# A change to a kernel

A Trainium2 kernel in raw Bass. Each change is traced through the code before it is run; then its result is given, and at the end why.

## The inputs

From the reference program:

~~~python
D_MODEL = 2048
BATCH = 1
SEQ = 256
DEPTH = 1
GRID_W = 64
CTX_LEN = 256
N_MIXERS = 2
S5_GROUP = 16
S5_GROUPS = D_MODEL // S5_GROUP
S5_STATE = 64
S5_DT_MIN = 0.001
S5_DT_MAX = 0.1
HG_HEADS = 16
HG_DK = D_MODEL // HG_HEADS
HG_DV = D_MODEL // HG_HEADS
HG_CHUNK = 32
MLP_HIDDEN = 4 * D_MODEL
NORM_EPS = 1e-6
DEPTH_2 = 2
CONV_DIM = D_MODEL // 2
CONV_GROUPS = 8
CONV_GROUP_DIM = CONV_DIM // CONV_GROUPS
CONV_WIDTH = 31
CONV_PAD = (CONV_WIDTH - 1) // 2
SGU_DIM = D_MODEL // 2
SGU_HEADS = 8
SGU_HEAD_DIM = SGU_DIM // SGU_HEADS
CHUNK = 128
IN_DIM = 2 * CONV_DIM + 2 * SGU_DIM
MIX_DIM = CONV_DIM + SGU_DIM
FNET_GROUPS = 8
FNET_GROUP_DIM = D_MODEL // FNET_GROUPS
D_FF = ((8 * D_MODEL + 3 * 256 - 1) // (3 * 256)) * 256
N_EVEN = (DEPTH_2 + 1) // 2
N_ODD = DEPTH_2 // 2
RMS_EPS = 1e-6
LN_EPS = 1e-5
_first_inputs = second_inputs
_narrow_inputs = second_inputs
_drawn_inputs = setup_inputs
def setup_inputs(seed=0):
    out = dict(first_inputs(seed))
    for name, value in second_inputs(seed + 1).items():
        if name != "x":
            out[name + "_2"] = value
    return out
def setup_inputs(seed=0):
    import zlib
    import numpy as np
    out = dict(_drawn_inputs(seed))
    spreads = {}
    factors = {}
    for name, (base, spread) in spreads.items():
        noise = np.random.default_rng([zlib.crc32(name.encode()), seed]).standard_normal(out[name].shape)
        drawn = base * np.exp(spread * noise) if base else spread * noise
        out[name] = __import__('jax').numpy.asarray(drawn.astype(out[name].dtype))
    for name, factor in factors.items():
        out[name] = (out[name] * factor).astype(out[name].dtype)
    return out
~~~

## The kernel

This version passes the check below. Parts that the changes do not touch are left out, as marked.

~~~python
from contextlib import ExitStack
import numpy as np
import concourse.bass as bass
from concourse import mybir
F32 = mybir.dt.float32
F32R = mybir.dt.float32r
I32 = mybir.dt.int32
ALU = mybir.AluOpType
ACT = mybir.ActivationFunctionType
AX = mybir.AxisListType
P = 128
D = 2048
KT = D // P
TOK = 256
# ... lines 15 to 21 left out
UK, UN = 4, 512
SLOTS = 4
NT = UN // P
# ... lines 25 to 57 left out
    def __init__(self, eng, sem, base=0):
        self.eng, self.sem, self.n, self.base = eng, sem, 0, base
# ... lines 60 to 64 left out
def two_layer_kernel(nc, a, out):
    ctx = ExitStack()
    with ctx:
# ... lines 68 to 83 left out
        xin = whole("xin", [P, KT, 2 * TOK], F32R)
# ... lines 85 to 160 left out
        w_hi = gm("w_hi", [P, SLOTS, UK * UN], F32R)
        w_lo = gm("w_lo", [P, SLOTS, UK * UN], F32R)
        hid_at = gm.at
        hid = gm("hid", [P, KT, 2 * TOK], F32R)
        y_at = gm.at
        y = gm("y", [P, KT, TOK])
        xr = gm("xr", [P, KT, TOK])
        tmp = gm("tmp", [P, 2, NT, TOK])
# ... lines 169 to 188 left out
        dft_c = dft[:, 0:4 * HALF].rearrange("p (a b) -> p a b", a=4)
        dft_t = dft[:, 4 * HALF:4 * HALF + 2 * TOK].rearrange("p (a b) -> p a b", a=2)
        dft_sign = dft[:, 4 * HALF + 2 * TOK:4 * HALF + 2 * TOK + 1]
# ... lines 192 to 197 stand in the diff
        w_mod = a["w_mod"][0].rearrange("(k p) n -> p k n", p=P)
        c_view = [a["s5_c_re"][0].rearrange("d (k g) h p -> k (g h) d p", g=GT),
                  a["s5_c_im"][0].rearrange("d (k g) h p -> k (g h) d p", g=GT)]
# ... lines 201 to 211 left out
        for v in par_src:
            n, done = v.shape[0], 0
# ... lines 214 to 245 left out
        FF = a["ffn_w_gate_2"].shape[2]
        FULL = FF // (KT * P)
        REST = FF % (KT * P) // UN
        MLP_PARTS = a["w_mlp_in"].shape[2] // (KT * P)
# ... lines 250 to 256 left out
        GLU, MLP = (0, 0), (32, 8)
        AB_IN = (MLP[0] + 32 * MLP_PARTS, MLP[1] + 8 * MLP_PARTS)
        AB_OUT = (AB_IN[0] + 32, AB_IN[1] + 8)
        FFN0 = (AB_OUT[0] + 16, AB_OUT[1] + 4)
        FFN_UNITS, FFN_BLOCKS = 48 * FULL + 8 * REST + 4 * REST, 12 * FULL + 2 * REST + 4
        FNET = (FFN0[0] + FFN_UNITS, FFN0[1] + FFN_BLOCKS)
# ... lines 263 to 285 stand in the diff
            def __init__(self, n, block, post, gain, shift, sq, to_xin):
                self.n, self.block, self.post, self.gain, self.shift = n, block, post, gain, shift
                self.sq, self.to_xin = sq, to_xin
                self.xn = NCK * [0, 1, 3, 5].index(n)
                self.x0 = X_SEAM.get(n)
        def pcol(name, off=0):
            return lambda k: par[:, cols[name] + off + k:cols[name] + off + k + 1]
        SEAMS = [
            Seam(0, MLP[1], lambda k: coef[:, k:k + 1], lambda k: coef[:, KT + k:KT + k + 1],
# ... lines 295 to 299 left out
        SEAMS = {s.n: s for s in SEAMS}
        RAW_GAIN = {2: pcol("ffn_g"), 4: pcol("ffn_g", KT)}
        def GEMM_SP(sp):
            def unit(u, slot, src, k, col, early=None):
                if early is not None and early < SLOTS:
                    sp.wait_ge(ada_unit, ADA_UNITS - SLOTS + early + 1)
                else:
                    sp.wait_ge(lo_ready, u - (SLOTS - 1))
                sp.dma_start(raw[:, slot, :, :], src[:, ds(k * UK, UK), ds(col, UN)]).then_inc(raw_ready[slot], 16)
# ... lines 309 to 333 left out
            sp.wait_ge(conv_in_ready, 1)
            sp.wait_ge(conv_in2_ready, 1)
# ... lines 336 to 339 left out
            def ffn(l, base):
                with sp.Fori(0, FULL) as q:
                    with sp.Fori(0, 4) as i:
                        block_(48 * q + (8 * i + base), w_gate[l], q * (4 * UN) + i * UN)
                        block_(48 * q + (8 * i + (base + 4)), w_up[l], q * (4 * UN) + i * UN)
                    with sp.Fori(0, 4) as i:
                        block_(48 * q + (4 * i + (base + 32)), w_down[l], i * UN, q * 4)
                b2 = base + 48 * FULL
                with sp.Fori(0, REST) as i:
                    block_(8 * i + b2, w_gate[l], i * UN + FULL * 4 * UN)
                    block_(8 * i + (b2 + 4), w_up[l], i * UN + FULL * 4 * UN)
                b3 = b2 + 8 * REST
                for v in range(4 * REST):
# ... lines 353 to 359 stand in the diff
            ffn(1, FFN1[0])
            for t in range(4):
                dh, th = divmod(t, 2)
# ... lines 363 to 366 left out
        def GEMM_PE(pe):
            def block_(u, blk, half, operand, ready=None, units=4, slot0=0, between=None):
                if not isinstance(blk, int):
                    pe.wait_ge(folded, blk + (-1))
                elif blk > 1:
                    pe.wait_ge(folded, blk - 1)
                for k in range(units):
                    slot = (slot0 + k) % SLOTS
                    if ready is not None:
                        ready(k)
                    pe.wait_ge(lo_ready, u + (k + 1))
# ... lines 378 to 387 stand in the diff
            def xin_from(base):
                return lambda k: pe.wait_ge(xin_ready, base + k + 1)
            def hid_from(part):
                return lambda k: pe.wait_ge(hid_ready, part + (k + 2))
            def seam(s):
                pe.wait_ge(folded, s.block - 1)
                if s.post:
                    for c in range(NCK):
                        pe.wait_ge(y_sq, NCK * s.n + c + 1)
# ... lines 397 to 399 left out
                for c in range(NCK):
                    pe.wait_ge(x_sq, NCK * s.n + c + 1)
# ... lines 402 to 404 left out
            def mixer():
                pe.wait_ge(folded, AB_OUT[1])
# ... lines 407 to 409 left out
                ins.then_inc(ws_tr, 1)
                pe.wait_ge(conv_dve, (8 - CONV_POOL) * W_CONV)
                pe.wait_ge(conv_pool, CONV_POOL * W_CONV)
# ... lines 413 to 419 stand in the diff
                pe.wait_ge(conv_sqd, 1)
                for k in range(8):
                    ins = pe.matmul(ps[k // 2][:, k % 2 * TOK:(k % 2 + 1) * TOK], ones, conv_sq[:, k, :], start=True, stop=True)
                ins.then_inc(conv_var, 1)
                pe.wait_ge(v_sqd, 1)
                for k in range(8):
                    ins = pe.matmul(ps[7][:, 0:TOK], ones, tmp[:, k // 4, k % 4, :], start=(k == 0), stop=(k == 7))
                ins.then_inc(v_var, 1)
                pe.wait_ge(v_out, 1)
                pe.wait_ge(conv_ms, 1)
# ... lines 430 to 432 left out
                ins.then_inc(v_tr, 1)
# ... lines 434 to 474 left out
            def ffn(base, n, hid0):
                u0, b0 = base
                def sum_of_squares():
                    pe.wait_ge(x_red, n)
                    for part in range(2):
                        ins = pe.matmul(ps[4][:, 0:TOK], ones, conv_tmp[:, part, :], start=(part == 0), stop=(part == 1))
                    ins.then_inc(x_sum, 1)
                def gate_up(u, blk):
                    block_(u, blk, 0, hid)
                    block_(u + 4, blk + 1, 1, hid)
                def down(q):
                    with pe.Fori(0, 2) as i:
                        for j in range(2):
                            block_(48 * q + (8 * i + (u0 + 32 + 4 * j)), 12 * q + (2 * i + (b0 + 8 + j)), j, xin,
                                   hid_from(4 * q + hid0))
                block_(u0, b0, 0, hid, xin_from(X_SEAM[n]), between=sum_of_squares)
                pe.wait_ge(x_ms, n + 1)
                block_(u0 + 4, b0 + 1, 1, hid)
                with pe.Fori(1, 4) as i:
                    gate_up(8 * i + u0, 2 * i + b0)
                down(0)
                with pe.Fori(1, FULL) as q:
                    with pe.Fori(0, 4) as i:
                        gate_up(48 * q + (8 * i + u0), 12 * q + (2 * i + b0))
                    down(q)
                u1, b1 = u0 + 48 * FULL, b0 + 12 * FULL
                with pe.Fori(0, REST) as i:
                    gate_up(8 * i + u1, 2 * i + b1)
                u2, b2 = u1 + 8 * REST, b1 + 2 * REST
                for c in range(4):
                    block_(u2 + REST * c, b2 + c, c % 2, xin, hid_from(hid0 + 4 * FULL), REST, REST * c % SLOTS)
# ... lines 506 to 548 left out
            for t in range(4):
                dh, th = divmod(t, 2)
                for k in range(8):
                    pe.wait_ge(xn_ready, SEAMS[5].xn + 2 * dh + k // 4 + 1)
                    ins = pe.transpose(ps[2 * t + k // 4][:, k % 4 * P:(k % 4 + 1) * P], hf[:, 8 * dh + k, th * P:(th + 1) * P], ident)
                ins.then_inc(final_tr, 1)
        def first_high_parts(act, slots):
            for slot in slots:
                act.wait_ge(raw_ready[slot], 16 * (ADA_UNITS // SLOTS + 1))
                act.activation(w_hi[:, slot, :], raw[:, slot, :, :].rearrange("p k n -> p (k n)"), ACT.Copy).then_inc(hi_ready, 1)
        def first_low_parts(dve, slots):
            for slot in slots:
                dve.wait_ge(hi_ready, slot + 1)
                dve.tensor_tensor(w_lo[:, slot, :], raw[:, slot, :, :].rearrange("p k n -> p (k n)"),
                                  w_hi[:, slot, :].bitcast(F32), ALU.subtract).then_inc(lo_ready, 1)
        def GEMM_ACT(act):
            def split_unit(u, slot, dma, early=False):
                act.wait_ge(raw_ready[slot], dma)
                if not early:
                    act.wait_ge(pe_unit, u - (SLOTS - 1))
                act.activation(w_hi[:, slot, :], raw[:, slot, :, :].rearrange("p k n -> p (k n)"), ACT.Copy).then_inc(hi_ready, 1)
            ADA_DMA = ADA_UNITS // SLOTS
            def split(grp, early=False, slots=range(SLOTS)):
                for slot in slots:
                    split_unit(4 * grp + slot, slot, 16 * grp + 16 * (ADA_DMA + 1), early)
# ... lines 574 to 580 stand in the diff
                for c in range(0 if s.to_xin else REST, NCK):
                    square_x(s, c)
                act.wait_ge(x_ms, s.n + 1)
                act.activation(rs[:, 1, :], rs[:, 1, :], ACT.Sqrt).then_inc(x_root, 1)
                if s.to_xin:
                    for c in range(NCK):
                        act.wait_ge(xn_ready, s.xn + c + 1)
                        if s.shift:
                            for k in range(CH * c, CH * (c + 1)):
                                ins = act.activation(hf[:, k, :], hf[:, k, :], ACT.Identity, bias=s.shift(k))
# ... lines 591 to 630 stand in the diff
                    square_x(s, c)
                if s.n != 5:
                    split(g2 + REST, slots=(0, 1))
                square_x(s, REST - 1)
                if s.n != 5:
                    split(g2 + REST, slots=(2, 3))
            def copy_x(b):
                act.wait_ge(x_rows_tr, b + 1)
                act.activation(xr[:, 8 * b:8 * b + 8, :].rearrange("p k t -> p (k t)"),
                               acc[:, 4 * (1 - b):4 * (1 - b) + 4, :].rearrange("p b n -> p (b n)"), ACT.Copy).then_inc(x_turned, 1)
            act.wait_ge(z_lo, KT)
            act.wait_ge(ada_done, 1)
            for i in range(4):
                for g in (2 * i + 1, 2 * i + 2):
# ... lines 645 to 678 stand in the diff
            act.activation(conv_sq[:, :, :], z[:, 0:8, :], ACT.Square).then_inc(conv_sqd, 1)
            act.wait_ge(v_centred, 1)
            act.activation(tmp[:, :, :, :].rearrange("p a b t -> p (a b) t"), z[:, 24:32, :], ACT.Square).then_inc(v_sqd, 1)
            act.wait_ge(v_ms, 1)
            act.activation(rs[:, 0, :], rs[:, 0, :], ACT.Sqrt).then_inc(v_root, 1)
            act.wait_ge(conv_ms, 1)
            act.activation(conv_sq[:, :, :], conv_sq[:, :, :], ACT.Sqrt).then_inc(conv_root, 1)
            act.wait_ge(v_tr, 1)
            act.activation(vt[:, :, :, :].rearrange("p n h c -> p (n h c)"), acc[:, 0:4, :].rearrange("p b n -> p (b n)"), ACT.Copy).then_inc(v_sb, 1)
            act.wait_ge(conv_normed, 1)
            for c in range(2):
                for k in range(CH * c, CH * (c + 1)):
                    ins = act.activation(z[:, k, :], z[:, k, :], ACT.Silu, bias=par[:, cols["cln_b"] + k:cols["cln_b"] + k + 1],
                                         scale=par[:, cols["cln_g"] + k:cols["cln_g"] + k + 1])
                ins.then_inc(conv_out, 1)
            for c in range(2):
                act.wait_ge(conv_out, c + 1)
                act.activation(xin[:, CH * c:CH * (c + 1), 0:TOK], z[:, CH * c:CH * (c + 1), :], ACT.Copy).then_inc(xin_hi, 1)
# ... lines 697 to 704 stand in the diff
                    act.wait_ge(f1_done, g + 1)
                    if g >= 2:
                        act.wait_ge(f2_done, g - 1)
                    src, dst = ps[2 * (g % 2)], tmp[:, g % 2, 0:2, :]
                    act.activation(dst[:, :, 0:HALF], src.rearrange("p (a t) -> p a t", a=2)[:, :, 0:HALF], ACT.Copy)
                    act.activation(dst[:, 0, HALF:TOK], src[:, P - 1:0:-1], ACT.Copy)
                    act.activation(dst[:, 1, HALF:TOK], src[:, TOK + P - 1:TOK:-1], ACT.Identity, scale=dft_sign).then_inc(f1_sb, 1)
# ... lines 712 to 719 stand in the diff
                act.activation(out_rows[:, t, :], acc[:, 2 * t:2 * t + 2, :].rearrange("p b n -> p (b n)"), ACT.Copy).then_inc(final_sb, 1)
        def GEMM_DVE(dve):
            MUL, ADD, SUB = ALU.mult, ALU.add, ALU.subtract
            def split(grp, slots=range(SLOTS)):
                for slot in slots:
# ... lines 725 to 734 stand in the diff
                return dve.tensor_tensor(dst[:, k, TOK:2 * TOK], src, dst[:, k, 0:TOK].bitcast(F32), SUB).then_inc(done, 1)
            def rsqrt(n, src, part, ms, root, done, width, eps):
                dve.tensor_scalar(rs[:, part, :], src, 1.0 / width, eps, MUL, ADD).then_inc(ms, 1)
                dve.wait_ge(root, n)
                dve.reciprocal(rs[:, part, :], rs[:, part, :]).then_inc(done, 1)
                dve.wait_ge(done, n)
            def seam(s):
                n = s.n
                if s.post:
                    dve.wait_ge(y_sum, n + 1)
                    rsqrt(n + 1, ps[0][:, 0:TOK], 0, y_ms, y_root, y_rs, D, EPS)
                    for c in range(NCK):
# ... lines 747 to 749 left out
                        dve.wait_ge(y_normed, NCK * n + c + 1)
                        dve.tensor_tensor(xr[:, chunk(c), :], xr[:, chunk(c), :], y[:, chunk(c), :], ADD).then_inc(x_new, 1)
                dve.wait_ge(x_sum, n + 1)
                rsqrt(n + 1, ps[1][:, 0:TOK], 1, x_ms, x_root, x_rs, D, EPS)
                for c in range(NCK + 1):
                    if c < NCK:
                        for k in range(CH * c, CH * (c + 1)):
                            ins = dve.scalar_tensor_tensor(hf[:, k, :], xr[:, k, :], s.gain(k), rs[:, 1, :], MUL, MUL)
                        ins.then_inc(xn_ready, 1)
# ... lines 759 to 761 left out
            def fourier(s):
# ... lines 763 to 765 left out
                def even_odd(c):
                    for k in range(CH * c, CH * (c + 1)):
                        ins = dve.scalar_tensor_tensor(hf[:, k, :], xr[:, k, :], s.gain(k), rs[:, 1, :], MUL, MUL)
                    ins.then_inc(xn_ready, 1)
                    dve.wait_ge(xn_ready, SEAMS[3].xn + c + 1)
                    low, high = hf[:, chunk(c), 1:P], hf[:, chunk(c), TOK - 1:P:-1]
                    dve.tensor_tensor(odd[:, chunk(c), 1:P], low, high, SUB).then_inc(f_odd, 1)
# ... lines 773 to 777 left out
                for g in range(8):
                    dve.wait_ge(f_hi, g + 1)
                    rest(xin, ps[4 + g % 2].rearrange("p (k t) -> p k t", k=2), slice(2 * g, 2 * g + 2), f_lo)
                    if g == 0:
                        even_odd(3)
            def hidden(n, c, half, dst):
                dve.wait_ge(hid_hi, n + 1)
                rest(dst, tmp[:, half], chunk(c), hid_ready)
            def join_raw(n, units, blk, bias):
# ... lines 787 to 801 stand in the diff
                    for k in range(CH * c, CH * (c + 1)):
                        ins = dve.scalar_tensor_tensor(hid[:, k, TOK:2 * TOK], xr[:, k, :], gain(k), hid[:, k, 0:TOK].bitcast(F32), MUL, SUB)
                    ins.then_inc(xin_ready, 1)
                    if c >= NCK - 2:
                        part = slice(0, CH * (NCK - 1)) if c == NCK - 2 else chunk(c)
                        dve.wait_ge(x_sq, NCK * n + c + 1)
# ... lines 808 to 852 stand in the diff
                    upto = REST * (c + 2) if c < 3 else REST * 4
                    for v in range(ahead, min(upto, REST * 4)):
                        split(g2 + v // SLOTS, [v % SLOTS])
# ... lines 856 to 864 stand in the diff
            dve.tensor_tensor(coef[:, 0:KT], ada[:, 0:KT], par[:, cols["mix_post"]:cols["mix_post"] + KT], MUL).then_inc(y_added, 1)
            dve.tensor_tensor(coef[:, 2 * KT:3 * KT], ada[:, 3 * KT:4 * KT], par[:, cols["mlp_post"]:cols["mlp_post"] + KT], MUL).then_inc(hid_ready, 1)
            dve.scalar_tensor_tensor(coef[:, KT:2 * KT], ada[:, 2 * KT:3 * KT], 1.0, par[:, cols["mlp_pre"]:cols["mlp_pre"] + KT],
                                     ADD, MUL).then_inc(coef_ready, 1)
            with dve.Fori(0, 4) as i:
                split(2 * i + 1)
# ... lines 871 to 878 stand in the diff
            seam(SEAMS[0])
            G = MLP[0] // 4
            with dve.Fori(0, MLP_PARTS) as q:
                with dve.Fori(0, 2) as i:
# ... lines 883 to 900 stand in the diff
                if first == 0:
                    for k in tiles:
                        dve.tensor_scalar(z[:, k, :], conv_in[:, k, 0:TOK], par[:, cols["dw_w"] + k:cols["dw_w"] + k + 1],
                                          par[:, cols["dw_b"] + k:cols["dw_b"] + k + 1], MUL, ADD).then_inc(conv_dve, 1)
                    first = 1
                before = (4 - CONV_POOL) * W_CONV if tiles[0] > CONV_POOL else 0
                with dve.Fori(first, last) as w:
                    for n, k in enumerate(tiles):
                        x, c = conv_in[:, k, ds(w, TOK)], par[:, ds(8 * w + (cols["dw_w"] + k), 1)]
                        dve.wait_ge(conv_dve, len(tiles) * w + (before + n + 1 - len(tiles)))
# ... lines 911 to 919 stand in the diff
                    convolve(first_half, 0, 16)
                if j == 3:
                    convolve(first_half, 16, W_CONV)
                if j == 4:
                    dve.wait_ge(gate_sig, 2)
                    dve.tensor_tensor(conv_in[:, 4:8, PAD:PAD + TOK], z[:, 4:8, :], z[:, 12:16, :], MUL).then_inc(conv_in2_ready, 1)
                    dve.wait_ge(conv_in2_ready, 1)
                if j >= 4:
                    convolve(second_half, 7 * (j - 4), min(7 * (j - 3), 26))
            convolve(second_half, 26, W_CONV)
            zc, zu, zv = z[:, 0:8, :], z[:, 16:24, :], z[:, 24:32, :]
            flat = "p k t -> p (k t)"
            lower = acc[:, 0:4, :].rearrange("p b n -> p (b n)")
            def wide(v):
                return v.unsqueeze(1).broadcast_to([P, 8, TOK])
            dve.wait_ge(conv_mean, 1)
            dve.scalar_tensor_tensor(zc.rearrange(flat), lower, -1.0 / P, zc.rearrange(flat), MUL, ADD).then_inc(conv_centred, 1)
            dve.wait_ge(v_mean, 1)
            dve.tensor_scalar(rs[:, 1, :], ps[4][:, 0:TOK], 1.0 / (8 * P), None, MUL).then_inc(v_mu, 1)
            dve.wait_ge(v_mu, 1)
            dve.tensor_tensor(zv, zv, wide(rs[:, 1, :]), SUB).then_inc(v_centred, 1)
            dve.wait_ge(conv_var, 1)
            dve.tensor_scalar(conv_sq[:, :, :].rearrange(flat), lower, 1.0 / P, LN_EPS, MUL, ADD).then_inc(conv_ms, 1)
            dve.wait_ge(v_var, 1)
            rsqrt(1, ps[7][:, 0:TOK], 0, v_ms, v_root, v_rs, 8 * P, LN_EPS)
            dve.tensor_tensor(zv, zv, wide(rs[:, 0, :]), MUL).then_inc(v_scaled, 1)
            dve.wait_ge(v_scaled, 1)
# ... lines 947 to 949 left out
            ins.then_inc(v_out, 1)
            dve.wait_ge(conv_root, 1)
            dve.reciprocal(conv_sq[:, :, :], conv_sq[:, :, :]).then_inc(conv_rs, 1)
            dve.wait_ge(conv_rs, 1)
            dve.tensor_tensor(zc, zc, conv_sq[:, :, :], MUL).then_inc(conv_normed, 1)
            for c in range(2):
                dve.wait_ge(mixed, c + 1)
                dve.tensor_tensor(z[:, 16 + CH * c:16 + CH * (c + 1), :].rearrange(flat), z[:, 16 + CH * c:16 + CH * (c + 1), :].rearrange(flat),
                                  acc[:, 4 + 2 * c:6 + 2 * c, :].rearrange("p b n -> p (b n)"), MUL).then_inc(gated, 1)
            for c in range(4):
# ... lines 960 to 970 stand in the diff
            pool.wait_ge(x_new, NCK)
            pool.memset(yflat, 0.0).then_inc(y_zero, 1)
            pool.wait_ge(x_new, 2 * NCK)
            pool.memset(conv_in[:, :, 0:PAD], 0.0)
            pool.memset(conv_in[:, :, PAD + TOK:], 0.0).then_inc(pad_zero, 1)
            pool.wait_ge(gate_sig, 1)
            pool.tensor_tensor(conv_in[:, 0:4, PAD:PAD + TOK], z[:, 0:4, :], z[:, 8:12, :], ALU.mult).then_inc(conv_in_ready, 1)
            pool.wait_ge(pad_zero, 1)
            pool.wait_ge(conv_in_ready, 1)
            step = 0
            for w in range(W_CONV):
                for k in range(CONV_POOL):
                    x, c = conv_in[:, k, w:w + TOK], par[:, cols["dw_w"] + 8 * w + k:cols["dw_w"] + 8 * w + k + 1]
                    if w == 0:
                        pool.tensor_scalar(z[:, k, :], x, c, par[:, cols["dw_b"] + k:cols["dw_b"] + k + 1],
                                           ALU.mult, ALU.add).then_inc(conv_pool, 1)
                    else:
                        pool.wait_ge(conv_pool, step - 1)
                        pool.tensor_scalar(conv_tmp[:, step % 2, :], x, c, None, ALU.mult).then_inc(conv_mul, 1)
# ... lines 990 to 998 stand in the diff
        BLOCK_COL = {MOD[b][v]: (1 - v) * D + b * UN for b in range(4) for v in range(2)}
        BLOCK_COL.update({m: 2 * D + n * UN for n, m in enumerate(ADA)})
        def ada_units(queue, m, units=range(UK)):
            col = BLOCK_COL[m]
            for k in units:
                if m:
                    queue.wait_ge(ada_unit, 4 * m + (k - 3))
                queue.dma_start(raw[:, k, :, :], w_mod[:, k * UK:(k + 1) * UK, col:col + UN]).then_inc(raw_ready[k], 16)
        @block.sync
        def _(sp):
# ... lines 1009 to 1017 left out
            def load_xs(half):
                for s in range(2):
                    sp.dma_start(xs[s * NCH:(s + 1) * NCH, :, :], xch[s][:, 4 * half:4 * half + 4, :]).then_inc(xs_in, 16)
# ... lines 1021 to 1064 left out
        def _(pe):
# ... lines 1066 to 1077 left out
            def select_b(n):
                ri, d = n % 2, n // 2
                for h in range(GRP):
                    bank = ps[3 + 2 * (n % 2) + h // 8]
# ... lines 1082 to 1772 left out
~~~

## The check

Each version is built for the chip and then run in the instruction-level simulator with its race detector on. The run must end, and the outputs must be finite and agree with the reference within bounds. A version can fail by a data race, a semaphore race, a deadlock, NaN or inf, wrong values, a read of memory that it has not written, or a refusal by the build. The simulator fills memory that was never written with NaN and refuses most reads of bytes that still belong to an earlier tile.

## Change 1, to the kernel above

~~~diff
--- before.py
+++ after.py
@@ -192,6 +192,7 @@
         odd = Region(hid_at + 16 * KB, hid_at + 24 * KB)("odd", [P, KT, P])
         acc = ctx.enter_context(nc.psum_tensor("acc", [P, 8, 512], F32))
         ps = [acc[:, i, :] for i in range(8)]
+        sums = [acc[:, 4 * h:4 * h + 4, 0:TOK] for h in range(2)]
         r_dram = nc.dram_tensor("r_scratch", [2, GT, GRP, 15 * GRP], F32, kind="Internal").ap()
         x2, ctx2 = a["x"][0], a["ctx"][0]
         xch = [ctx2.rearrange("(c j) d -> c j d", j=L), x2.rearrange("(c j) d -> c j d", j=L)]
@@ -263,23 +264,21 @@
         FFN1 = (FNET[0] + 16, FNET[1] + 4)
         UNITS, BLOCKS = FFN1[0] + FFN_UNITS, FFN1[1] + FFN_BLOCKS
         HID0, HID1 = 4 * MLP_PARTS, 4 * MLP_PARTS + 4 * FULL + REST
-        Y_MLP, Y_FFN0 = 1 + 4, 1 + 4 + 4 * MLP_PARTS
-        Y_FFN1 = Y_FFN0 + 4 * (FULL + 1)
         CH = 4
         NCK = KT // CH
         X_SEAM = {0: 0, 1: NCK, 2: 3 * NCK, 4: 4 * NCK}
         X_MIX = 2 * NCK
-        (hi_ready, lo_ready, pe_unit, x_turned, folded, gate_act, h_ready, hid_hi, hid_ready, y_added, y_zero, x_rows_in,
+        (hi_ready, lo_ready, pe_unit, x_turned, folded, gate_act, relu_done, hid_hi, hid_ready, y_added, y_zero, x_rows_in,
          x_rows_tr, coef_ready, xin_hi, xin_ready, y_sq, y_sum, y_ms, y_root, y_rs, y_normed, x_new, x_sq, x_sum,
          x_ms, x_root, x_rs, xn_ready, xn_shifted, gate_sig, pad_zero, conv_in_ready, conv_in2_ready, conv_dve,
          conv_pool, conv_mul, conv_mean, conv_centred, conv_sqd, conv_var, conv_ms, conv_root, conv_rs, conv_normed,
-         conv_out, u_gelu, v_gelu, v_mean, v_mu, v_centred, v_sqd, v_var, v_ms, v_root, v_rs, v_scaled, v_out, v_tr,
+         conv_out, v_mean, v_mu, v_centred, v_sqd, v_var, v_ms, v_root, v_rs, v_scaled, v_out, v_tr,
          v_sb, sgu_in, ws_tr, ws_sb, mixed, gated, dft_in, f1_done, f1_sb, f2_done, f_hi, f_lo, f_odd, f_even, final_tr, final_sb,
          x_red, scaled, out_done) = (sem(n) for n in """
-            hi_ready lo_ready pe_unit x_turned folded gate_act h_ready hid_hi hid_ready y_added y_zero x_rows_in x_rows_tr
+            hi_ready lo_ready pe_unit x_turned folded gate_act relu_done hid_hi hid_ready y_added y_zero x_rows_in x_rows_tr
             coef_ready xin_hi xin_ready y_sq y_sum y_ms y_root y_rs y_normed x_new x_sq x_sum x_ms x_root x_rs
             xn_ready xn_shifted gate_sig pad_zero conv_in_ready conv_in2_ready conv_dve conv_pool conv_mul conv_mean
-            conv_centred conv_sqd conv_var conv_ms conv_root conv_rs conv_normed conv_out u_gelu v_gelu v_mean v_mu
+            conv_centred conv_sqd conv_var conv_ms conv_root conv_rs conv_normed conv_out v_mean v_mu
             v_centred v_sqd v_var v_ms v_root v_rs v_scaled v_out v_tr v_sb sgu_in ws_tr ws_sb mixed gated dft_in
             f1_done f1_sb f2_done f_hi f_lo f_odd f_even final_tr final_sb x_red scaled out_done""".split())
         class Seam:
@@ -353,7 +352,7 @@
                     unit(b3 + v, v % SLOTS, w_down[l], 4 * FULL + v % REST, v // REST * UN)
             ffn(0, FFN0[0])
             block_(FNET[0], w_fnet, 0)
-            sp.wait_ge(x_new, 4 * NCK)
+            sp.wait_ge(x_rs, 3)
             sp.dma_start(dft[:, :], a["c_dft"]).then_inc(dft_in, 16)
             with sp.Fori(1, 4) as i:
                 block_(4 * i + FNET[0], w_fnet, i * UN)
@@ -378,10 +377,10 @@
                     for q in range(UK):
                         for n in range(NT):
                             w = slice(q * UN + n * P, q * UN + (n + 1) * P)
-                            bank, kt = ps[4 * half + n], UK * k + q
-                            pe.matmul(bank, w_hi[:, slot, w], operand[:, kt, :], start=(kt == 0), stop=False)
-                            ins = pe.matmul(bank[:, 0:TOK], w_lo[:, slot, w], operand[:, kt, 0:TOK],
-                                            start=False, stop=(kt == UK * units - 1))
+                            o, kt = ps[4 * half + n][:, 0:TOK], UK * k + q
+                            pe.matmul(o, w_hi[:, slot, w], operand[:, kt, 0:TOK], start=(kt == 0), stop=False)
+                            pe.matmul(o, w_hi[:, slot, w], operand[:, kt, TOK:2 * TOK], start=False, stop=False)
+                            ins = pe.matmul(o, w_lo[:, slot, w], operand[:, kt, 0:TOK], start=False, stop=(kt == UK * units - 1))
                     ins.then_inc(pe_unit, 1)
                     if between is not None and k == 1:
                         between()
@@ -413,7 +412,6 @@
                 for k in range(8):
                     ins = pe.matmul(ps[k // 2][:, k % 2 * TOK:(k % 2 + 1) * TOK], ones, z[:, k, :], start=True, stop=True)
                 ins.then_inc(conv_mean, 1)
-                pe.wait_ge(v_gelu, 1)
                 for k in range(8):
                     ins = pe.matmul(ps[4][:, 0:TOK], ones, z[:, 24 + k, :], start=(k == 0), stop=(k == 7))
                 ins.then_inc(v_mean, 1)
@@ -574,7 +572,7 @@
             def seam(s):
                 if s.post:
                     for c in range(NCK):
-                        act.wait_ge(y_added, (Y_MLP, Y_FFN0)[s.n] - NCK + c + 1)
+                        act.wait_ge(*((y_added, c + 2) if s.n == 0 else (folded, s.block - NCK + c + 1)))
                         act.activation(s.sq[:, CH * c:CH * (c + 1), :], y[:, CH * c:CH * (c + 1), :], ACT.Square).then_inc(y_sq, 1)
                     act.wait_ge(y_ms, s.n + 1)
                     act.activation(rs[:, 0, :], rs[:, 0, :], ACT.Sqrt).then_inc(y_root, 1)
@@ -591,40 +589,40 @@
                             ins.then_inc(xn_shifted, 1)
                             act.wait_ge(xn_shifted, c + 1)
                         act.activation(xin[:, CH * c:CH * (c + 1), 0:TOK], hf[:, CH * c:CH * (c + 1), :], ACT.Copy).then_inc(xin_hi, 1)
-            def join_raw(n, grp):
+            def join_raw(n, grp, blk):
                 gain, k0 = RAW_GAIN[n], X_SEAM[n]
                 for c in range(NCK):
                     split(grp + 1 + c)
-                    act.wait_ge(x_new, NCK * n + c + 1)
+                    act.wait_ge(folded, blk + c + 1)
                     for k in range(CH * c, CH * (c + 1)):
                         ins = act.activation(hid[:, k, 0:TOK], xr[:, k, :], ACT.Identity, scale=gain(k))
                     ins.then_inc(xin_hi, 1)
                     act.activation(y[:, CH * c:CH * (c + 1), :], xr[:, CH * c:CH * (c + 1), :], ACT.Square).then_inc(x_sq, 1)
                 act.wait_ge(x_ms, n + 1)
                 act.activation(rs[:, 1, :], rs[:, 1, :], ACT.Sqrt).then_inc(x_root, 1)
-            def hidden(n, chunk, half, dst):
-                act.wait_ge(h_ready, n + 1)
+            def hidden(blk, chunk, half, dst):
+                act.wait_ge(folded, blk + 1)
                 act.activation(dst[:, ds(CH * chunk, CH) if not isinstance(chunk, int) else slice(CH * chunk, CH * (chunk + 1)), 0:TOK],
                                tmp[:, half], ACT.Copy).then_inc(hid_hi, 1)
             def square_x(s, c):
-                act.wait_ge(x_new, NCK * s.n + c + 1)
+                act.wait_ge(*((x_new, NCK * s.n + c + 1) if s.post else (folded, s.block - NCK + c + 1)))
                 act.activation(s.sq[:, CH * c:CH * (c + 1), :], xr[:, CH * c:CH * (c + 1), :], ACT.Square).then_inc(x_sq, 1)
-            def ffn(base, s, hid0):
-                g0, scaled0 = base[0] // 4, 2 * (hid0 - HID0)
-                def gate_up(grp, nth, n, chunk):
+            def ffn(base, s):
+                g0, b0 = base[0] // 4, base[1]
+                def gate_up(grp, blk, chunk):
                     split(grp + 1)
-                    act.wait_ge(scaled, nth + 1)
+                    act.wait_ge(folded, blk + 1)
                     act.activation(tmp[:, 0], tmp[:, 0], ACT.Silu).then_inc(gate_act, 1)
                     split(grp + 2)
-                    hidden(n, chunk, 1, xin)
+                    hidden(blk + 1, chunk, 1, xin)
                 with act.Fori(0, FULL) as q:
                     with act.Fori(0, 4) as i:
-                        gate_up(12 * q + (2 * i + g0), 8 * q + (2 * i + scaled0), 4 * q + (i + hid0), i)
+                        gate_up(12 * q + (2 * i + g0), 12 * q + (2 * i + b0), i)
                     with act.Fori(0, 4) as i:
                         split(12 * q + (i + (g0 + 9)))
-                g1, s1, h1 = g0 + 12 * FULL, scaled0 + 8 * FULL, hid0 + 4 * FULL
+                g1, b1 = g0 + 12 * FULL, b0 + 12 * FULL
                 with act.Fori(0, REST) as i:
-                    gate_up(2 * i + g1, 2 * i + s1, i + h1, i)
+                    gate_up(2 * i + g1, 2 * i + b1, i)
                 g2 = g1 + 2 * REST
                 for c in range(REST - 1):
                     split(g2 + 1 + c)
@@ -645,34 +643,35 @@
                     split(g, slots=(0, 1))
                     if g in (3, 4):
                         copy_x(g - 3)
-                    split(g, slots=(2, 3))
-                act.wait_ge(folded, 2 * i + 2)
-                act.activation(tmp[:, 1], tmp[:, 1], ACT.Sigmoid).then_inc(gate_act, 1)
+                    split(g, slots=(2,))
+                    if g == 2 * i + 2:
+                        act.wait_ge(pe_unit, 4 * g)
+                        act.wait_ge(folded, 2 * i + 1)
+                        act.wait_ge(y_added, i + 1)
+                        act.activation(tmp[:, 1], sums[1], ACT.Sigmoid).then_inc(folded, 1)
+                    split(g, slots=(3,))
             seam(SEAMS[0])
             G = MLP[0] // 4
             with act.Fori(0, MLP_PARTS) as q:
                 with act.Fori(0, 2) as i:
                     for j in range(2):
                         split(8 * q + (2 * i + (G + 1 + j)))
-                        hidden(4 * q + (2 * i + j), 2 * i + j, j, hid)
+                        act.wait_ge(pe_unit, 32 * q + (8 * i + (MLP[0] + 4 * j + 4)))
+                        act.wait_ge(hid_ready, 4 * q + (2 * i + (j + 1)))
+                        act.activation(tmp[:, j], sums[j], ACT.Relu).then_inc(relu_done, 1)
+                        hidden(8 * q + (2 * i + (MLP[1] + j)), 2 * i + j, j, hid)
                 with act.Fori(0, 4) as i:
                     split(8 * q + (i + (G + 5)))
             seam(SEAMS[1])
             G = AB_IN[0] // 4
-            for half in range(2):
-                split(G + 1 + 2 * half)
-                split(G + 2 + 2 * half)
-                act.wait_ge(folded, AB_IN[1] + 2 * half + 2)
-                gate = z[:, 8 + 4 * half:12 + 4 * half, :]
-                act.activation(gate, gate, ACT.Sigmoid).then_inc(gate_sig, 1)
-            with act.Fori(0, 2) as i:
-                split(i + (G + 5))
-            act.wait_ge(folded, AB_IN[1] + 6)
-            act.activation(z[:, 16:24, :], z[:, 16:24, :], ACT.Gelu).then_inc(u_gelu, 1)
-            with act.Fori(0, 2) as i:
-                split(i + (G + 7))
-            act.wait_ge(folded, AB_IN[1] + 8)
-            act.activation(z[:, 24:32, :], z[:, 24:32, :], ACT.Gelu).then_inc(v_gelu, 1)
+            for j in range(8):
+                split(G + 1 + j)
+                if j in (0, 2):
+                    continue
+                place, func = {1: (8, ACT.Sigmoid), 3: (12, ACT.Sigmoid)}.get(j, (4 * j, ACT.Gelu))
+                act.wait_ge(pe_unit, AB_IN[0] + 4 * j + 4)
+                act.wait_ge(folded, AB_IN[1] + j)
+                act.activation(z[:, place:place + 4, :], sums[j % 2], func).then_inc(folded, 1)
             act.wait_ge(ws_tr, 1)
             act.activation(wst[:, :, :], acc[:, 5:7, :].rearrange("p b (h q) -> p (b h) q", q=P), ACT.Copy).then_inc(ws_sb, 1)
             act.wait_ge(conv_centred, 1)
@@ -697,8 +696,8 @@
             for c in range(2):
                 act.wait_ge(gated, c + 1)
                 act.activation(xin[:, CH * (c + 2):CH * (c + 3), 0:TOK], z[:, 16 + CH * c:16 + CH * (c + 1), :], ACT.Copy).then_inc(xin_hi, 1)
-            join_raw(2, AB_OUT[0] // 4)
-            ffn(FFN0, SEAMS[3], HID0)
+            join_raw(2, AB_OUT[0] // 4, AB_OUT[1])
+            ffn(FFN0, SEAMS[3])
             seam(SEAMS[3])
             for g in range(9):
                 if g < 8:
@@ -712,8 +711,8 @@
                 if g:
                     act.wait_ge(f2_done, g)
                     act.activation(xin[:, 2 * g - 2:2 * g, 0:TOK], ps[4 + (g - 1) % 2].rearrange("p (k t) -> p k t", k=2), ACT.Copy).then_inc(f_hi, 1)
-            join_raw(4, FNET[0] // 4)
-            ffn(FFN1, SEAMS[5], HID1)
+            join_raw(4, FNET[0] // 4, FNET[1])
+            ffn(FFN1, SEAMS[5])
             seam(SEAMS[5])
             for t in range(4):
                 act.wait_ge(final_tr, t + 1)
@@ -725,10 +724,13 @@
                     dve.wait_ge(hi_ready, 4 * grp + (slot + 1))
                     dve.tensor_tensor(w_lo[:, slot, :], raw[:, slot, :, :].rearrange("p k n -> p (k n)"),
                                       w_hi[:, slot, :].bitcast(F32), SUB).then_inc(lo_ready, 1)
-            def fold(units_done, half, dst, done=None):
+            def fold(units_done, half, dst):
                 dve.wait_ge(pe_unit, units_done)
-                dve.tensor_reduce(dst, acc[:, 4 * half:4 * half + 4, :].rearrange("p a (t b) -> p a b t", t=2),
-                                  AX.X, ADD).then_inc(folded, 1)
+                dve.tensor_copy(dst, sums[half]).then_inc(folded, 1)
+            def fold_into(units_done, blk, half, dst):
+                dve.wait_ge(pe_unit, units_done)
+                dve.wait_ge(folded, blk)
+                dve.tensor_tensor(dst, dst, sums[half], ADD).then_inc(folded, 1)
             def chunk(c):
                 return slice(CH * c, CH * (c + 1)) if isinstance(c, int) else ds(CH * c, CH)
             def rest(dst, src, k, done):
@@ -787,15 +789,14 @@
                 gain, grp = RAW_GAIN[n], units // 4
                 for c in range(NCK):
                     split(grp + 1 + c, range(SLOTS if c < NCK - 1 else SLOTS - 1))
-                    dve.wait_ge(x_new, NCK * n + c)
-                    fold(units + 4 * c + 4, c % 2, tmp[:, c % 2])
-                    dve.wait_ge(folded, blk + c + 1)
                     if bias:
+                        dve.wait_ge(pe_unit, units + 4 * c + 4)
+                        dve.wait_ge(folded, blk + c)
                         for k in range(CH * c, CH * (c + 1)):
-                            ins = dve.scalar_tensor_tensor(xr[:, k, :], tmp[:, c % 2, k % CH, :], bias(k), xr[:, k, :], ADD, ADD)
-                        ins.then_inc(x_new, 1)
+                            ins = dve.scalar_tensor_tensor(xr[:, k, :], sums[c % 2][:, k % CH, :], bias(k), xr[:, k, :], ADD, ADD)
+                        ins.then_inc(folded, 1)
                     else:
-                        dve.tensor_tensor(xr[:, chunk(c), :], xr[:, chunk(c), :], tmp[:, c % 2], ADD).then_inc(x_new, 1)
+                        fold_into(units + 4 * c + 4, blk + c, c % 2, xr[:, chunk(c), :])
                     if c == NCK - 1:
                         split(grp + NCK, [SLOTS - 1])
                     dve.wait_ge(xin_hi, X_SEAM[n] + c + 1)
@@ -808,45 +809,34 @@
                         dve.tensor_reduce(conv_tmp[:, c - (NCK - 2), :], y[:, part, :].rearrange("p k t -> p t k"), AX.X, ADD).then_inc(x_red, 1)
                 dve.wait_ge(x_sum, n + 1)
                 rsqrt(n + 1, ps[4][:, 0:TOK], 1, x_ms, x_root, x_rs, D, EPS)
-            def add_to_y(units, blk, half, c, n, hidden_before):
-                dve.wait_ge(hid_ready, hidden_before)
-                dve.wait_ge(y_added, n)
-                fold(units, half, tmp[:, half])
-                dve.wait_ge(folded, blk + 1)
-                dve.tensor_tensor(y[:, chunk(c), :], y[:, chunk(c), :], tmp[:, half], ADD).then_inc(y_added, 1)
-            def ffn(base, s, hid0, gate0, y0, zeros):
+            def ffn(base, s, hid0, gate0):
                 u0, b0 = base
-                g0, scaled0 = u0 // 4, 2 * (hid0 - HID0)
+                g0 = u0 // 4
                 rstd = rs[:, 1, :].unsqueeze(1).broadcast_to([P, NT, TOK])
-                def gate_up(grp, blk, nth, n, gate, c, added):
+                def gate_up(grp, blk, n, gate, c):
                     split(grp + 1)
-                    dve.wait_ge(y_added, added)
                     dve.wait_ge(hid_ready, n + 1)
-                    fold(4 * grp + 4, 0, tmp[:, 0])
-                    dve.wait_ge(folded, blk + 1)
+                    dve.wait_ge(pe_unit, 4 * grp + 4)
+                    dve.wait_ge(folded, blk)
+                    dve.tensor_tensor(tmp[:, 0], sums[0], rstd, MUL).then_inc(folded, 1)
+                    split(grp + 2, (0,))
+                    dve.wait_ge(gate_act, gate + 1)
                     dve.tensor_tensor(tmp[:, 0], tmp[:, 0], rstd, MUL).then_inc(scaled, 1)
-                    split(grp + 2)
-                    fold(4 * grp + 8, 1, tmp[:, 1])
-                    dve.wait_ge(folded, blk + 2)
-                    dve.tensor_tensor(tmp[:, 1], tmp[:, 1], rstd, MUL).then_inc(scaled, 1)
-                    dve.wait_ge(gate_act, gate + 1)
-                    dve.wait_ge(scaled, nth + 2)
-                    dve.tensor_tensor(tmp[:, 1], tmp[:, 1], tmp[:, 0], MUL).then_inc(h_ready, 1)
+                    split(grp + 2, (1, 2, 3))
+                    dve.wait_ge(pe_unit, 4 * grp + 8)
+                    dve.wait_ge(scaled, gate + 1)
+                    dve.tensor_tensor(tmp[:, 1], sums[1], tmp[:, 0], MUL).then_inc(folded, 1)
                     hidden(n, c, 1, xin)
                 with dve.Fori(0, FULL) as q:
                     with dve.Fori(0, 4) as i:
-                        gate_up(12 * q + (2 * i + g0), 12 * q + (2 * i + b0), 8 * q + (2 * i + scaled0), 4 * q + (i + hid0),
-                                4 * q + (i + gate0), i, 4 * q + y0)
-                    dve.wait_ge(y_zero, zeros)
+                        gate_up(12 * q + (2 * i + g0), 12 * q + (2 * i + b0), 4 * q + (i + hid0), 4 * q + (i + gate0), i)
                     with dve.Fori(0, 2) as i:
                         for j in range(2):
                             split(12 * q + (2 * i + (g0 + 9 + j)))
-                            add_to_y(48 * q + (8 * i + (u0 + 36 + 4 * j)), 12 * q + (2 * i + (b0 + 8 + j)), j, 2 * i + j,
-                                     4 * q + (2 * i + (y0 + j)), 4 * q + (hid0 + 5))
-                g1, b1, h1, y1 = g0 + 12 * FULL, b0 + 12 * FULL, hid0 + 4 * FULL, y0 + 4 * FULL
-                s1 = scaled0 + 8 * FULL
+                            fold_into(48 * q + (8 * i + (u0 + 36 + 4 * j)), 12 * q + (2 * i + (b0 + 8 + j)), j, xr[:, chunk(2 * i + j), :])
+                g1, b1, h1 = g0 + 12 * FULL, b0 + 12 * FULL, hid0 + 4 * FULL
                 with dve.Fori(0, REST) as i:
-                    gate_up(2 * i + g1, 2 * i + b1, 2 * i + s1, i + h1, i + (gate0 + 4 * FULL), i, y1)
+                    gate_up(2 * i + g1, 2 * i + b1, i + h1, i + (gate0 + 4 * FULL), i)
                 g2, b2 = g1 + 2 * REST, b1 + 2 * REST
                 ahead = SLOTS
                 for c in range(4):
@@ -856,9 +846,7 @@
                     ahead = max(ahead, min(upto, REST * 4))
                     if c == 3 and s.n != 5:
                         split(g2 + REST, (0, 1, 2))
-                    add_to_y(4 * g2 + REST * (c + 1), b2 + c, c % 2, c, y1 + c, h1 + REST + 1)
-                    dve.wait_ge(y_added, y1 + c + 1)
-                    dve.tensor_tensor(xr[:, chunk(c), :], xr[:, chunk(c), :], y[:, chunk(c), :], ADD).then_inc(x_new, 1)
+                    fold_into(4 * g2 + REST * (c + 1), b2 + c, c % 2, xr[:, chunk(c), :])
                 if s.n != 5:
                     split(g2 + REST, (3,))
             dve.wait_ge(ada_done, 1)
@@ -871,8 +859,7 @@
                 dve.wait_ge(y_added, i + 1)
                 fold(8 * i + 4, 0, tmp[:, 0])
                 split(2 * i + 2)
-                fold(8 * i + 8, 1, tmp[:, 1])
-                dve.wait_ge(gate_act, i + 1)
+                dve.wait_ge(folded, 2 * i + 2)
                 dve.tensor_tensor(y[:, chunk(i), :], tmp[:, 0], tmp[:, 1], MUL).then_inc(y_added, 1)
             dve.wait_ge(coef_ready, 1)
             dve.wait_ge(x_turned, 2)
@@ -883,18 +870,15 @@
                     for j in range(2):
                         n = 4 * q + (2 * i + j)
                         split(8 * q + (2 * i + (G + 1 + j)))
-                        dve.wait_ge(y_added, 4 * q + Y_MLP)
-                        dve.wait_ge(hid_ready, n + 1)
-                        fold(32 * q + (8 * i + (MLP[0] + 4 * j + 4)), j, tmp[:, j])
-                        dve.wait_ge(folded, 8 * q + (2 * i + (MLP[1] + j + 1)))
-                        dve.scalar_tensor_tensor(tmp[:, j], tmp[:, j], 0.0, tmp[:, j], ALU.max, MUL).then_inc(h_ready, 1)
+                        dve.wait_ge(relu_done, n + 1)
+                        dve.wait_ge(folded, 8 * q + (2 * i + (MLP[1] + j)))
+                        dve.scalar_tensor_tensor(tmp[:, j], sums[j], 0.0, tmp[:, j], ALU.max, MUL).then_inc(folded, 1)
                         hidden(n, 2 * i + j, j, hid)
                 dve.wait_ge(y_zero, 1)
                 with dve.Fori(0, 2) as i:
                     for j in range(2):
                         split(8 * q + (2 * i + (G + 5 + j)))
-                        add_to_y(32 * q + (8 * i + (MLP[0] + 20 + 4 * j)), 8 * q + (2 * i + (MLP[1] + 4 + j)), j, 2 * i + j,
-                                 4 * q + (2 * i + (Y_MLP + j)), 4 * q + 5)
+                        fold_into(32 * q + (8 * i + (MLP[0] + 20 + 4 * j)), 8 * q + (2 * i + (MLP[1] + 4 + j)), j, y[:, chunk(2 * i + j), :])
             seam(SEAMS[1])
             G = AB_IN[0] // 4
             def convolve(tiles, first, last):
@@ -911,9 +895,10 @@
                         dve.scalar_tensor_tensor(z[:, k, :], x, c, z[:, k, :], MUL, ADD).then_inc(conv_dve, 1)
             first_half, second_half = range(CONV_POOL, 4), range(4, 8)
             for j in range(8):
-                place = (0, 8, 4, 12, 16, 20, 24, 28)[j]
                 split(G + 1 + j)
-                fold(AB_IN[0] + 4 * j + 4, j % 2, z[:, place:place + 4, :])
+                if j in (0, 2):
+                    dve.wait_ge(folded, AB_IN[1] + j)
+                    fold(AB_IN[0] + 4 * j + 4, 0, z[:, 4 * (j // 2):4 * (j // 2) + 4, :])
                 if j == 2:
                     dve.wait_ge(conv_in_ready, 1)
                     dve.wait_ge(pad_zero, 1)
@@ -960,11 +945,11 @@
                 dve.wait_ge(xin_hi, X_MIX + c + 1)
                 rest(xin, z[:, CH * c:CH * (c + 1), :] if c < 2 else z[:, 8 + CH * c:8 + CH * (c + 1), :], chunk(c), xin_ready)
             join_raw(2, AB_OUT[0], AB_OUT[1], None)
-            ffn(FFN0, SEAMS[3], HID0, 4, Y_FFN0, 2)
+            ffn(FFN0, SEAMS[3], HID0, 0)
             fourier(SEAMS[3])
             dve.wait_ge(f2_done, 8)
             join_raw(4, FNET[0], FNET[1], pcol("fnet_b"))
-            ffn(FFN1, SEAMS[5], HID1, 4 + HID1 - HID0, Y_FFN1, 3)
+            ffn(FFN1, SEAMS[5], HID1, HID1 - HID0)
             seam(SEAMS[5])
         def GEMM_POOL(pool):
             yflat = y[:, :, :].rearrange("p k t -> p (k t)")
@@ -990,9 +975,6 @@
                         pool.wait_ge(conv_mul, step + 1 - CONV_POOL)
                         pool.tensor_tensor(z[:, k, :], z[:, k, :], conv_tmp[:, step % 2, :], ALU.add).then_inc(conv_pool, 1)
                     step += 1
-            for n in (2, 4):
-                pool.wait_ge(x_rs, n + 1)
-                pool.memset(yflat, 0.0).then_inc(y_zero, 1)
         block = ctx.enter_context(nc.Block())
         MOD = [(0, 1), (2, 3), (6, 8), (10, 12)]
         ADA = [4, 5, 7, 9, 11] + list(range(13, 24))
~~~

### Trace

1. Hunks in diff order:
 - `sums[h]` is a view of columns 0:256 of banks 4h..4h+3.
 - The `Y_*` constants, `h_ready`, `u_gelu` and `v_gelu` go; `relu_done` arrives; `gate_sig` stays declared.
 - The SP wait before the `dft` load moves from `x_new` 16 to `x_rs` 3.
 - PE `block_` issues three 256-column matmuls into one region instead of a 512-column and a 256-column one.
 - The PE mixer drops `v_gelu`.
 - ACT `seam`, `join_raw`, `hidden`, `square_x` and `ffn` wait on `folded`.
 - ACT GLU, MLP and AB phases read PSUM directly, and some increment `folded`.
 - DVE gets a copying `fold` and an accumulating `fold_into`; `join_raw`, `ffn`, GLU, MLP and AB follow.
 - POOL loses the later memsets of `y`.

2. Matmul group. For half 0, n = 0, k = 0, q = 0: the first `pe.matmul(o, w_hi..., operand[:, kt, 0:TOK], start=(kt == 0)...)` starts bank 0. The hi·lo and lo·hi products then accumulate, and the last one stops at kt = 15. Each n has its own bank, so no start clears another open group. The old reduce added columns 0:256 and 256:512; that sum now forms in PSUM. The arithmetic agrees.

3. Are two engines incrementing `folded` ordered in GLU? At i = 0, DVE waits `y_added` 1 and folds, making `folded` 1. ACT waits `pe_unit` 8, `folded` 1 and `y_added` 1, then writes `tmp[:, 1]` and makes it 2. DVE waits for 2, multiplies, and makes `y_added` 2. At i = 3 the values are 7, then 8. Each increment is behind a wait for the one before it, and `y_added` i+1 protects `tmp[:, 1]`.

4. Does holding back slot 3 block GLU? At g = 2 ACT waits `pe_unit` 8, which needs only group 1, split by DVE earlier. DVE's `split(2)` stalls on slot 3 until the sigmoid is issued, but `fold(4, 0, ...)` stands before it and supplies `folded` 1. No cycle there.

5. Seam 0: `y_added` c+2 asks for 2, 3, 4, 5, the four products' values. Seam 1: with MLP_PARTS = 4, AB_IN is (160, 40), and the waits are `folded` 37 to 40, the last four down folds.

6. MLP, first trip (n = 0): ACT waits `pe_unit` 36 and `hid_ready` 1 (set by the coefficient operation), writes relu to `tmp[:, 0]`, and makes `relu_done` 1. DVE waits `relu_done` 1 and `folded` 8, computes max(x, 0) times relu, and makes `folded` 9. ACT `hidden` waits 9. A middle trip, q = 1, i = 1, j = 1, gives n = 7: `pe_unit` 80, `hid_ready` 8, `folded` 19 then 20. At the last up block, n = 15, the waits are `hid_ready` 16 and `folded` 35. ACT and DVE reads of one bank are ordered by `relu_done`, and `hid_ready` n+1 covers the reuse of `tmp`. Down trips accumulate in `y` behind `y_zero` 1, each behind `folded` blk.

7. The removed fold waits on `y_added` and `hid_ready` protected `tmp` in the down phase. `fold_into` does not use `tmp` there, so nothing is lost.

8. AB phase, `folded` 40 at entry. j = 0: DVE waits 40 and makes 41. j = 1: ACT waits `pe_unit` 168 and `folded` 41, writes `z[:, 8:12]`, and makes 42. j = 2 is DVE's, 42 to 43; j = 3 to 7 are ACT's, ending at 48 = AB_OUT[1]. The counts and places match the old tuple (0, 8, 4, 12, 16, ...).

9. Which waits went with the removed AB block? The deleted line was `act.activation(gate, gate, ACT.Sigmoid).then_inc(gate_sig, 1)`, run for two halves. The new line is `act.activation(z[:, place:place + 4, :], sums[j % 2], func).then_inc(folded, 1)`. Does anything still need `gate_sig`? POOL, outside every hunk, has `pool.wait_ge(gate_sig, 1)` before its product of `z[:, 0:4, :]` and `z[:, 8:12, :]` that increments `conv_in_ready`. DVE at j = 4, likewise outside every hunk, has `dve.wait_ge(gate_sig, 2)`.

10. Does another line increment `gate_sig`? The ACT stream from seam 0 to the mixer is printed in the diff, and its gate sigmoids raise only `folded`. The GLU sigmoid, too, raises `folded`. No printed line on PE, DVE, POOL or SP increments it. Some lines are left out, but the printed producer was exactly the deleted one, and the waits for 1 and 2 match its two halves.

11. Run forward: POOL passes `x_new` 8, zeroes the pads, then stops at `gate_sig` 1 with the value 0. `conv_in_ready` stays 0. DVE finishes j = 0, waits `folded` 42 at j = 2, folds to 43, then stops at `dve.wait_ge(conv_in_ready, 1)`. SP stops at its own `sp.wait_ge(conv_in_ready, 1)`. ACT can do j = 3 (`folded` 44), and then its split of group G + 5 needs later `raw` loads. Those loads need `lo_ready` from DVE's stopped splits. No stopped engine can raise `gate_sig`. The Trainium skill names an unsatisfiable set of semaphore waits as a usual cause of a kernel hang.

12. Later places, briefly. FFN: `hid_ready` is 17 after MLP and `gate_up` asks HID0 + 1 = 17. DVE makes `folded`, ACT's Silu waits for it and makes `gate_act` 1, and DVE then waits that count from gate0 = 0; `gate_act` no longer counts in GLU. gate·rstd, Silu, times rstd, times up keeps the scaling. For `dft`, `x_rs` 3 follows `join_raw(2)` and its last use of `y`; the lines placing `dft` are left out.

13. Forecast: the arithmetic and the shared `folded` count hold in the phases traced, and no earlier fault appears. The two surviving waits on `gate_sig` have lost their only printed producer. POOL, DVE and SP therefore stop in the AB phase on every schedule, so a deadlock is forecast.

Verdict before the run: it deadlocks (chance of passing: 3 in 100).

### Result

The version deadlocked.

~~~text
DeadlockException: Deadlock detected!
simulate(): machine quiescent with 41 timeline(s) still parked — deadlock:
  core 0 I-16592: parked on SemWait { wait: SyncWait { sync_type: semaphore, id: 111, ant_name: Some("raw_ready0"), wait_mode: sem_ge_imm, wait_value: Some(1120), wait_reg: None }, receive_overhead_ns: 4 }
  core 0 I-19066: parked on SemWait { wait: SyncWait { sync_type: semaphore, id: 204, ant_name: Some("conv_in_ready"), wait_mode: sem_ge_imm, wait_value: Some(1), wait_reg: None }, receive_overhead_ns: 11 }
  core 0 I-20887: parked on SemWait { wait: SyncWait { sync_type: semaphore, id: 202, ant_name: Some("gate_sig"), wait_mode: sem_ge_imm, wait_value: Some(1), wait_reg: None }, receive_overhead_ns: 35 }
  core 0 I-21177: parked on SemWait { wait: SyncWait { sync_type: semaphore, id: 173, ant_name: Some("lo_ready"), wait_mode: sem_ge_reg, wait_value: None, wait_reg: Some("SP_tmp_785") }, receive_overhead_ns: 0 }
  core 0 I-7083: parked on SemWait { wait: SyncWait { sync_type: semaphore, id: 173, ant_name: Some("lo_ready"), wait_mode: sem_ge_reg, wait_value: None, wait_reg: Some("PE_tmp_7080") }, receive_overhead_ns: 29 }
[cut]
~~~

## Trying a fix

Steps 9 to 11 found this: I-20887 is parked on `gate_sig` 1, and I-19066 on the `conv_in_ready` that follows it. The repair must give POOL and DVE (`gate_sig` 2) completion signals; `folded` 42 and 44 already cover their operands, so both waits move there.

~~~diff
--- before.py
+++ after.py
@@ -907,5 +907,5 @@
                     convolve(first_half, 16, W_CONV)
                 if j == 4:
-                    dve.wait_ge(gate_sig, 2)
+                    dve.wait_ge(folded, AB_IN[1] + 4)
                     dve.tensor_tensor(conv_in[:, 4:8, PAD:PAD + TOK], z[:, 4:8, :], z[:, 12:16, :], MUL).then_inc(conv_in2_ready, 1)
                     dve.wait_ge(conv_in2_ready, 1)
@@ -959,5 +959,5 @@
             pool.memset(conv_in[:, :, 0:PAD], 0.0)
             pool.memset(conv_in[:, :, PAD + TOK:], 0.0).then_inc(pad_zero, 1)
-            pool.wait_ge(gate_sig, 1)
+            pool.wait_ge(folded, AB_IN[1] + 2)
             pool.tensor_tensor(conv_in[:, 0:4, PAD:PAD + TOK], z[:, 0:4, :], z[:, 8:12, :], ALU.mult).then_inc(conv_in_ready, 1)
             pool.wait_ge(pad_zero, 1)
~~~

POOL's wait for 42 covers the writes of z tiles 0 to 3 and 8 to 11; DVE's wait for 44 covers tiles 4 to 7 and 12 to 15. Each `folded` increment in the AB phase waits for the one before it, so the extra increments up to 48 are ordered after the counted ones. Neither wait depends on work behind it. The remaining risk is a fault in the mixer, FFN or Fourier phases, which the deadlock kept from running. Chance of passing: 88 in 100.

The patched version passed the check.

The run confirms the two moved waits; the patched version was not run on a chip. The patch cures the fault and keeps the change: both products wait for the writes of what they read, and no overlap is given up, since `folded` 42 and 44 are the counts of the second and fourth AB results. The mixer, FFN and Fourier risk in the forecast did not come true. `gate_sig` stays declared, with no printed use left to mend.

## Why change 1 failed

The rule is the code's: a wait needs an increment that reaches its value. Before the change, the two deleted sigmoid passes raised `gate_sig` to 1 and 2 and so satisfied these same waits. A chip would hang as well: the Trainium skill's page on debugging hangs names unsatisfiable semaphore waits as a usual cause (not run).

The trace in hindsight. The forecast was right, and by the real cause. Steps 9 and 10 decided it. Step 10 covers printed lines only; the message confirms that `gate_sig` never reached 1.

Step 11 has one false claim: "SP stops at its own `sp.wait_ge(conv_in_ready, 1)`". The message parks the wait on register `SP_tmp_785` on `lo_ready`, so SP stopped on an earlier load wait. The rest of step 11 recounts: `x_new` 8, `folded` 43 then 44, and a later `raw` load missing for ACT.

Step 5's 37 to 40 assumes a seam 1 block of 40, whose line is left out. The failing run does not reach step 12's FFN and `dft` code, which lies after the stop; the patched version leaves that code unchanged and passed.

To carry over. When a change removes an operation's completion increment or moves it to another semaphore, search every engine's program, unchanged lines included, for waits on the old semaphore and check that each value waited for can still be reached.
